# Two-layer modulated convolution and gated-mixer trunk with routed experts

A Trainium2 kernel in Tile, and a series of changes to it. Each change is traced through the code, then its result is given.

The kernel runs two layers over 512 tokens: layer 0 mixes with a 31-tap gated convolution, layer 1 with a three-tap gated mixer, and each is followed by 32 routed experts in 16 passes. Weights arrive through six `ring` tiles: `pump` starts the loads of `todo` in order while `state["out"]` is below 6, `unit()` hands out the oldest tile and `done()` gives its count back. The modulation vectors of `mods[i]` are products of the activated `c` with `ada_w`; `Ada` accumulates them in PSUM on TensorE, `copy()` moves the sums out and `finish()` transposes them and writes eight columns per vector. Most temporaries share the `w2` tag with `NW2 = 21` slots, and PSUM is split into four "a", two "b" and two "c" banks. Tracked reads and writes of the tiles order the engines, while slots are handed out at first writes, in code order within a tag.

## The inputs

The reference program's inputs, by name, type and shape:

~~~text
x: float32 [1, 512, 1024]
c: float32 [1, 1024]
ada_w: float32 [2, 1024, 6144]
ada_b: float32 [2, 6144]
a_w_in: float32 [1, 1024, 2048]
a_b_in: float32 [1, 2048]
a_w_dw: float32 [1, 31, 1024]
a_b_dw: float32 [1, 1024]
a_ln_g: float32 [1, 1024]
a_ln_b: float32 [1, 1024]
a_w_out: float32 [1, 1024, 1024]
a_b_out: float32 [1, 1024]
b_w_in: float32 [1, 1024, 3072]
b_w_dw: float32 [1, 3, 1024]
b_w_out: float32 [1, 1024, 1024]
mix_ln_g: float32 [2, 1024]
mix_ln_b: float32 [2, 1024]
ffn_ln_g: float32 [2, 1024]
ffn_ln_b: float32 [2, 1024]
r_w_group: float32 [2, 1024, 4]
r_b_group: float32 [2, 4]
r_w_expert: float32 [2, 1024, 32]
r_b_expert: float32 [2, 32]
e_w_gate: float32 [2, 32, 1024, 512]
e_w_up: float32 [2, 32, 1024, 512]
e_w_down: float32 [2, 32, 512, 1024]
~~~

## The kernel

This version passes the check below. Parts that the changes do not touch are left out, as marked.

~~~python
from collections import deque
from contextlib import ExitStack
from itertools import zip_longest
import concourse.bass as bass
import concourse.tile as tile
from concourse import mybir
from concourse._compat import with_exitstack
F32 = mybir.dt.float32
F32R = mybir.dt.float32r
BF = mybir.dt.bfloat16
I32 = mybir.dt.int32
AF = mybir.ActivationFunctionType
OP = mybir.AluOpType
AX = mybir.AxisListType
ET = mybir.EngineType
D = 1024
SEQ = 512
KD = 8
NQ = 4
DEPTH = 2
NE = 32
NG = 4
CAP = 64
TAPS = 31
ALPHA = (2.0 * DEPTH) ** 0.25
EPS = 1e-5
RING = 6
NW2 = 21
LAST = 3
BIG = 1e30
FAR = 4096.0
PASSES = ((2, 2), (1, 1, 1, 1), (4,), (2, 2), (3, 1), (2, 2), (4,), (2, 2), (2, 2), (3, 1), (4,), (2, 2), (2, 2),
          (2, 2), (4,), (1, 1, 1, 1))
NP = len(PASSES)
SLOTS = [n for p in PASSES for n in p]
FIRST = [sum(len(p) for p in PASSES[:g]) for g in range(NP)]
RANKS = [-2, -1] + [0] * (NE - 2)
for _r, _p in enumerate(sorted(range(2, NE), key=lambda p: (-SLOTS[p], p))):
    RANKS[_p] = _r
STEPS = (0, 2, 2, 2, 2, 1, 1, 0)
TAPS_PE = (0, 0, 0, 0, 0, 0, 0, 10)
TAPS_G = (12, 12, 12, 12, 12, 11, 11, 6)
@with_exitstack
def trunk_kernel(ctx: ExitStack, tc: tile.TileContext, x, c, ada_w, ada_b, a_w_in, a_b_in, a_w_dw, a_b_dw,
                 a_ln_g, a_ln_b, a_w_out, a_b_out, b_w_in, b_w_dw, b_w_out, mix_ln_g, mix_ln_b, ffn_ln_g,
                 ffn_ln_b, r_w_group, r_b_group, r_w_expert, r_b_expert, e_w_gate, e_w_up, e_w_down, out,
                 dbg=None, stop=None):
    nc = tc.nc
    sb = ctx.enter_context(tc.tile_pool(name="sb", bufs=1))
    pp = ctx.enter_context(tc.tile_pool(name="pp", bufs=1, space=bass.MemoryType.PSUM))
    ctx.enter_context(tc.manual_schedule())
    V, S, G, PE = nc.vector, nc.scalar, nc.gpsimd, nc.tensor
    def T(shape, dt, tag, bufs=1):
        return sb.tile(shape, dt, name=tag, tag=tag, bufs=bufs)
    def W(shape, dt=F32):
        return sb.tile(shape, dt, name="w2", tag="w2", bufs=NW2)
    def M(shape, dt=F32):
        return sb.tile(shape, dt, name="w4", tag="w4", bufs=4)
    PB = {"a": 4, "b": 2, "c": 2}
    def P(tag, shape=(128, 512)):
        return pp.tile(list(shape), F32, name="p" + tag, tag=tag, bufs=PB[tag])
    def bc(ap, shape):
        return ap.to_broadcast(shape)
    todo, have = deque(), deque()
    state = {"out": 0}
    ids = {}
    def pump(n=RING):
        while todo and state["out"] < n:
            have.append(todo.popleft()())
            state["out"] += 1
    def unit():
        return have.popleft()
    def done(n=1):
        state["out"] -= n
        pump()
    def R(shape):
        return sb.tile(shape, F32, name="ring", tag="ring", bufs=RING)
    def u_ada(i, r, kp):
        def f():
            t = R([128, 2, 2048])
            nc.sync.dma_start(t, ada_w[i, kp * 256:(kp + 1) * 256, r * 2048:(r + 1) * 2048]
                              .rearrange("(k p) n -> p k n", p=128))
            return t
        return f
    def u_ada1(i, v, kq):
        def f():
            t = R([128, 4, D])
            w = ada_w[i, kq * 512:(kq + 1) * 512, v * D:(v + 1) * D].rearrange("(k p) n -> p k n", p=128)
            for z in (slice(0, 3), slice(3, 4)) if kq else (slice(0, 4),):
                nc.sync.dma_start(t[:, z], w[:, z])
            return t
        return f
    def u_ain(q):
        def f():
            t = R([128, KD, 2, 256])
            for h in (1, 0):
                nc.sync.dma_start(t[:, :, h, :], a_w_in[0, :, h * D + q * 256:h * D + q * 256 + 256]
                                  .rearrange("(k p) n -> p k n", p=128))
            return t
        return f
    def u_bin(nb):
        def f():
            t = R([128, 3, KD, 128])
            for z, part in enumerate((1, 2, 0)):
                nc.sync.dma_start(t[:, z], b_w_in[0, :, part * D + nb * 128:part * D + nb * 128 + 128]
                                  .rearrange("(k p) n -> p k n", p=128))
            return t
        return f
    def u_out(w, h):
        def f():
            t = R([128, 4, D])
            nc.sync.dma_start(t, w[h * 512:(h + 1) * 512, :].rearrange("(k p) n -> p k n", p=128))
            return t
        return f
    def experts(i, g):
        if g == 0:
            return [slice(0, 1), slice(1, 2)]
        if (i, g) not in ids:
            ids[i, g] = [bass.ds(nc.values_load(ids[i][:1, p:p + 1], engines=[ET.SP], min_val=0, max_val=NE - 1), 1)
                         for p in range(FIRST[g], FIRST[g] + len(PASSES[g]))]
        return ids[i, g]
    def u_gu(i, g, u):
        def f():
            n = 4 // len(PASSES[g])
            t = R([128, 4 // n, n, 2, 512])
            for s, e in enumerate(experts(i, g)):
                for z, w in enumerate((e_w_gate, e_w_up)):
                    nc.sync.dma_start(t[:, s, :, z, :], w[i, e, u * n * 128:(u + 1) * n * 128, :]
                                      .rearrange("o (k p) n -> p (o k) n", p=128))
            return t
        return f
    def u_dn(i, g, u):
        def f():
            n = 4 // len(PASSES[g])
            t = R([128, 4 // n, n, D])
            for s, e in enumerate(experts(i, g)):
                nc.sync.dma_start(t[:, s], e_w_down[i, e, u * n * 128:(u + 1) * n * 128, :]
                                  .rearrange("o (k p) n -> p (o k) n", p=128))
            return t
        return f
    def q_ada(i, r):
        return [u_ada(i, r, kp) for kp in range(4)]
    todo += [u_ada1(0, 1, 0), u_ada1(0, 1, 1), u_ain(0), u_ada1(0, 0, 0), u_ada1(0, 0, 1)]
    rest = deque(q_ada(0, 1) + q_ada(0, 2) + q_ada(1, 0))
    for nb, n in enumerate(STEPS):
        todo += [u_ain(nb // 2)] if nb and nb % 2 == 0 else []
        todo += [rest.popleft() for _ in range(n)]
    for i in range(DEPTH):
        if i == 1:
            todo += [u_bin(nb) for nb in range(3)] + [u_ada1(1, 4, 0), u_ada1(1, 4, 1)] + [u_bin(nb) for nb in range(3, KD)]
        else:
            todo += list(rest)[:-1]
        todo += [u_out((a_w_out, b_w_out)[i][0], h) for h in range(2)]
        todo += [u_ada1(1, 5, 0), u_ada1(1, 5, 1)] if i else list(rest)[-1:] + q_ada(1, 1)
        for g in range(NP):
            n = len(PASSES[g])
            todo += [u_gu(i, g, u) for u in range(2 * n)] + [u_dn(i, g, u) for u in range(n)]
    rows = [W([128, 128]) for _ in range(5)]
    RC = {}
    def prow(E, t, r, ap):
        n = ap.shape[0]
        E.dma_start(rows[t][r:r + n, :], ap)
        return r + n
    r = prow(nc.sync, 0, 0, c.rearrange("o (r p) -> (o r) p", p=128))
    prow(nc.sync, 0, r, ada_b.rearrange("l (r p) -> (l r) p", p=128))
    X = T([128, NQ, D], F32, "X")
    nc.sync.dma_start(X, x[0].rearrange("(q p) d -> p q d", p=128))
    pump(1)
    r = 0
# ... lines 170 to 180 left out
    def half(q, h):
        return X[:, q, h * 512:(h + 1) * 512]
    def load_router(i):
        t = W([128, KD, NG + NE])
        S.dma_start(t[:, :, :NG], r_w_group[i].rearrange("(k p) n -> p k n", p=128))
        S.dma_start(t[:, :, NG:], r_w_expert[i].rearrange("(k p) n -> p k n", p=128))
        return t
    def fold_router(i, rw, aff, off):
        p = P("c")
        for k in range(KD):
            PE.matmul(p[:, :NG + NE], bc(off[:, k:k + 1], [128, 128]), rw[:, k, :], start=k == 0, stop=k == KD - 1)
        V.tensor_add(rb[:, i, :], rb[:, i, :], p[:, :NG + NE])
        V.tensor_mul(rw, rw, bc(aff[:, :, None], [128, KD, NG + NE]))
    IOTA = dict(allow_small_or_imprecise_dtypes=True)
    jp = W([128, 128], I32)
    G.iota(jp, pattern=[[1, 128]], base=0, channel_multiplier=-1)
    ident = T([128, 128], F32, "ident")
    V.tensor_scalar(ident, jp, 0.0, None, op0=OP.is_equal)
    before = T([128, 128], BF, "before")
    V.tensor_scalar(before, jp, 0.0, None, op0=OP.is_gt)
    ones_b = T([128, 128], BF, "ones_b")
    V.memset(ones_b, 1.0)
    mw = W([128, 128])
    V.memset(mw, 1.0 / D)
    few = T([128, 6], F32, "few")
    epst, warm, shb = few[:, 0:1], few[:, 1:2], few[:, 2:6]
    V.memset(epst, EPS)
    U = T([128, KD * SEQ], F32, "RC")
    ut = [U[:, (nb % 4) * 544:(nb % 4) * 544 + TAPS - 1 + SEQ] for nb in range(KD)]
    for nb in range(4):
        G.memset(ut[nb][:, :TAPS - 1], 0.0)
    slot = T([128, 128], F32, "slot")
    G.iota(slot, pattern=[[1, 128]], base=0, channel_multiplier=0, **IOTA)
    rev = T([128, NE], F32, "rev")
    G.iota(rev, pattern=[[-1, NE]], base=NE, channel_multiplier=0, **IOTA)
    lim = T([1, 8], F32, "lim")
    G.iota(lim, pattern=[[CAP, 8]], base=0, channel_multiplier=0, **IOTA)
    ecol = T([NE, 4], F32, "ecol")
    G.iota(ecol[:, 0:1], pattern=[[0, 1]], base=0, channel_multiplier=1, **IOTA)
    V.tensor_scalar(ecol[:, 1:2], ecol[:, 0:1], -1.0, float(NE), op0=OP.mult, op1=OP.add)
    V.tensor_scalar(ecol[:, 2:3], ecol[:, 0:1], 2.0, None, op0=OP.is_ge)
    V.tensor_scalar(ecol[:, 3:4], ecol[:, 0:1], 2.0, 0.0, op0=OP.subtract, op1=OP.min)
# ... lines 223 to 245 left out
    def columns(t, n, dst):
        p = P("b")
        PE.transpose(p[:, :n], rows[t][:n, :], ident[:n, :n])
        V.tensor_copy(dst, p[:, :n])
    def pcol(name, j, n=1):
        return colP[:, RC[name] + j:RC[name] + j + n]
    columns(0, 104, colA)
    cact = T([128, KD], F32, "cact")
    S.activation(cact, colA[:, :KD], AF.Silu)
    cw = W([128, KD, 32])
    V.tensor_copy(cw, bc(cact[:, :, None], [128, KD, 32]))
    mods = [T([128, 48], F32, f"mods{i}") for i in range(DEPTH)]
    class Ada:
        def __init__(self, i, v, tag, n=2):
            self.i, self.v, self.n, self.tag, self.k, self.p = i, v, n, tag, 0, None
        def step(self, n=1):
            for _ in range(n):
                if self.p is None:
                    self.p = P(self.tag, (128, 256 * self.n))
                w = unit()
                c = 256 * self.n
                for kk in range(4 // self.n):
                    for j in range(4):
                        PE.matmul(self.p[32 * j:32 * j + 32, :], cw[:, self.k, :], w[:, kk, j * c:(j + 1) * c],
                                  start=self.k == 0, stop=self.k == KD - 1)
                    self.k += 1
                done()
            return self
        def copy(self):
            self.s = W([128, 256 * self.n])
            S.activation(self.s, self.p, AF.Copy)
            return self
        def finish(self):
            i, s, n = self.i, self.s, 2 * self.n
            q = P(self.tag, (128, 256 * self.n))
            for b in range(n):
                PE.transpose(q[:, b * 128:(b + 1) * 128], s[:, b * 128:(b + 1) * 128], ident)
            o = self.v * 8
            z = slice(o, o + 4 * n)
            V.tensor_add(mods[i][:, z].rearrange("p (j b) -> p b j", b=n),
                         q.rearrange("p (b j r) -> p b j r", b=n, r=32)[:, :, :, 0],
                         colA[:, 8 + i * 48:][:, z].rearrange("p (j b) -> p b j", b=n))
            for v in (1, 2, 4, 5):
                if self.v <= v < self.v + self.n:
                    V.tensor_scalar(mod(i, v), mod(i, v), 1.0, None, op0=OP.add)
    def mod(i, v):
        return mods[i][:, v * 8:v * 8 + 8]
    def affine(g, b, sc, sh):
        a = T([128, KD], F32, "affA", 2)
        o = T([128, KD], F32, "affB", 2)
        V.tensor_mul(a, g, sc)
        V.tensor_mul(o, b, sc)
        V.tensor_add(o, o, sh)
        return a, o
    def row(cols, scale=1.0, tag="b"):
        res = []
        for h in range(2):
            p = P(tag)
            for b in range(4):
                PE.transpose(p[:, b * 128:(b + 1) * 128], bc(cols[:, h * 4 + b:h * 4 + b + 1], [128, 128]), ident)
            res.append(W([128, 512]))
            S.activation(res[h], p, AF.Copy, scale=scale)
        return res
    def split(hi, lo, x, E=None):
        S.activation(hi, x, AF.Copy)
        (E or V).tensor_sub(lo, x, hi.bitcast(F32))
    def mm3(p, ah, al, bh, bl, start, stop):
        PE.matmul(p, ah, bh, start=start, stop=False)
        PE.matmul(p, ah, bl, start=False, stop=False)
        PE.matmul(p, al, bh, start=False, stop=stop)
    def spread(halves, then=None, between=None):
        st = T([128, 2, 6], F32, "bst", 2)
        for h in range(2):
            V.bn_stats(st[:, h, :], halves[h])
            if between and not h:
                between()
        mv = T([128, 4], F32, "mv", 2)
        V.bn_aggr(mv[:, 0:2], st)
        if then:
            then()
        S.activation(mv[:, 2:3], mv[:, 1:2], AF.Sqrt, bias=epst, scale=1.0)
        return mv
    def invert(mv):
        V.reciprocal(mv[:, 2:3], mv[:, 2:3])
        V.tensor_scalar(mv[:, 3:4], mv[:, 0:1], mv[:, 2:3], -1.0, op0=OP.mult, op1=OP.mult)
    def ln(q, then=None):
        mv = spread([half(q, 0), half(q, 1)], then)
        invert(mv)
        for h in range(2):
            if h:
                V.tensor_scalar(half(q, h), half(q, h), mv[:, 2:3], mv[:, 3:4], op0=OP.mult, op1=OP.add)
            else:
                S.activation(half(q, h), half(q, h), AF.Identity, bias=mv[:, 3:4], scale=mv[:, 2:3])
    def to_channels(q, a, o):
        res = []
        for h in range(2):
            p = P("c", (128, 4, 128))
            t = W([128, 4, 128])
            for b in range(4):
                k = h * 4 + b
                PE.transpose(p[:, b, :], X[:, q, k * 128:(k + 1) * 128], ident)
            for b in range(4):
                k = h * 4 + b
                if h == 0:
                    S.activation(t[:, b, :], p[:, b, :], AF.Identity, bias=o[:, k:k + 1], scale=a[:, k:k + 1])
                else:
                    V.tensor_scalar(t[:, b, :], p[:, b, :], a[:, k:k + 1], o[:, k:k + 1], op0=OP.mult, op1=OP.add)
            res.append(t)
        return res
    def scale_rows(q, a, o):
        for h in range(2):
            G.tensor_mul(half(q, h), half(q, h), a[h])
            G.tensor_add(half(q, h), half(q, h), o[h])
    class Out:
        def __init__(self, grow):
            self.w, self.grow, self.ws, self.u, self.ready = [unit(), unit()], grow, {}, {}, -1
        def fold(self, k):
            self.ws[k] = []
            for h in range(2):
                z = self.w[k // 4][:, k % 4, h * 512:(h + 1) * 512]
                G.tensor_mul(z, z, self.grow[h])
                hi = W([128, 512], F32R)
                S.activation(hi, z, AF.Copy)
                self.ws[k].append((hi, W([128, 512], F32R), z))
        def low(self, k):
            self.ready = k
            for hi, lo, z in self.ws[k]:
                V.tensor_sub(lo, z, hi.bitcast(F32))
            if k % 4 == 3:
                done()
        def early(self, k, u):
            t = W([128, 512], F32R), W([128, 512], F32R)
            split(*t, u)
            self.u[k] = t
        def run(self, uT, pre, uh, ul, extra, turn, copies, logits, choose, fill):
            def u(k):
                if k not in self.u:
                    pre(k)
                    S.activation(uh[:, k, :], uT[k // 2][:, k % 2, :], AF.Copy)
            def u_low(k):
                if k not in self.u:
                    V.tensor_sub(ul[:, k, :], uT[k // 2][:, k % 2, :], uh[:, k, :].bitcast(F32))
                    self.u[k] = uh[:, k, :], ul[:, k, :]
            def prod(k, q, halves=(0, 1)):
                qs = slice(q * 128, (q + 1) * 128)
                ukh, ukl = self.u[k]
                for h in halves:
                    mm3(acc[q, h], ukh[:, qs], ukl[:, qs], *self.ws[k][h][:2], start=k == 0, stop=k == KD - 1)
# ... lines 394 to 444 left out
    for k in range(KD):
# ... lines 446 to 450 left out
        else:
            V.tensor_copy(xT[k // 2][:, k % 2, :], p)
    Ada(0, 1, "b", 1).step(2).copy().finish()
    hT = T([128, KD, SEQ], F32, "RB")
    for k in range(KD):
        if k % 3 == 2:
            S.activation(hT[:, k, :], xT[k // 2][:, k % 2, :], AF.Copy, scale=mod(0, 1)[:, k:k + 1])
        else:
            V.tensor_scalar(hT[:, k, :], xT[k // 2][:, k % 2, :], mod(0, 1)[:, k:k + 1], None, op0=OP.mult)
    def columns_of_taps():
        for t, n, dst in ((1, n1, colP), (2, 128, dwc[:, :128]), (3, 120, dwc[:, 128:]), (4, 24, dwb)):
            columns(t, n, dst)
    class Shift:
        def spread(self):
            self.c = W([128, KD, 32])
            V.tensor_copy(self.c, bc(mod(0, 0)[:, :, None], [128, KD, 32]))
        def step(self, w):
            p = P("b", (128, 128))
            for k in range(KD):
                for j in range(4):
                    PE.matmul(p[32 * j:32 * j + 32, :], self.c[:, k, :], w[:, k, j // 2, j % 2 * 128:j % 2 * 128 + 128],
                              start=k == 0, stop=k == KD - 1)
            self.s = W([128, 128])
            S.activation(self.s, p, AF.Copy)
        def finish(self):
            q = P("b", (128, 128))
            PE.transpose(q, self.s, ident)
            V.tensor_add(shb.rearrange("p (h e) -> p h e", h=2), q.rearrange("p (h e r) -> p h e r", h=2, r=32)[:, :, :, 0],
                         pcol("b_in", 0, 16).rearrange("p (h e) -> p h e", h=2)[:, :, :2])
    uT = [M([128, 2, SEQ]) for _ in range(4)]
    vt = [uT[k // 2][:, k % 2, :] for k in range(KD)]
    def conv(nb):
        u = ut[nb]
        def src(j):
            return u[:, j:j + SEQ], dwc[:, j * 8 + nb:j * 8 + nb + 1]
        ne, ng = TAPS_PE[nb], TAPS_G[nb]
        vp = W([128, 512])
        for j in range(ng):
            a, wj = src(j)
            z = W([128, 512]) if j else vp
            S.activation(z, a, AF.Copy, scale=wj)
            if j:
                G.tensor_add(vp, vp, z)
        if ne:
            pe = P("a")
            for j in range(ne):
                PE.matmul(pe, diag[nb][j // 4][:, j % 4, :], src(ng + j)[0], start=j == 0, stop=j == ne - 1)
        acc = [P("b"), P("b")]
        for n, j in enumerate(range(ng + ne, TAPS)):
            a, wj = src(j)
            if n == 1 and nb >= 2:
                V.scalar_tensor_tensor(acc[n], a, wj, m0, op0=OP.mult, op1=OP.subtract)
            elif n < 2:
                V.tensor_scalar(acc[n], a, wj, 0.0 if n else pcol("b_dw", nb), op0=OP.mult, op1=OP.add)
            else:
                V.scalar_tensor_tensor(acc[n % 2], a, wj, acc[n % 2], op0=OP.mult, op1=OP.add)
        if nb == KD - 1:
            V.tensor_add(vp, vp, acc[1])
            V.tensor_add(vp, vp, pe)
            V.tensor_add(vt[nb], vp, acc[0])
        else:
            t = W([128, 512])
            V.tensor_copy(t, acc[1])
            V.tensor_add(t, t, acc[0])
            if ne:
                V.tensor_add(t, t, pe)
            G.tensor_add(vt[nb], vp, t)
    diag = {}
    def build_diag(nb):
        diag[nb] = [W([128, 4, 128]) for _ in range(0, TAPS_PE[nb], 4)]
        for j in range(TAPS_PE[nb]):
            t = TAPS_G[nb] + j
            S.activation(diag[nb][j // 4][:, j % 4, :], ident, AF.Copy, scale=dwc[:, t * 8 + nb:t * 8 + nb + 1])
    def moments(k):
        sq = W([128, 512])
        S.activation(sq, vt[k], AF.Square)
        for z, src in enumerate((vt[k], sq)):
            for q in range(NQ):
                PE.matmul(pm[32 * q:32 * q + 32, z, :], mw[:, 32 * q:32 * q + 32], src[:, q * 128:(q + 1) * 128],
                          start=k == 0 and z == 0, stop=k == KD - 1 and z == 1)
    def gate(nb):
        pg, pa = pga[nb]
        b = shb if nb < 2 else pcol("b_in", 0, 16)
        sg = W([128, 512])
        S.activation(sg, pg, AF.Sigmoid, bias=b[:, 2 + nb:3 + nb] if nb < 2 else b[:, 8 + nb:9 + nb], scale=1.0)
        V.scalar_tensor_tensor(ut[nb][:, TAPS - 1:], pa, b[:, nb:nb + 1], sg, op0=OP.add, op1=OP.mult)
    first, share, pga = Ada(0, 0, "b", 1), Shift(), {}
    rounds = [Ada(0, 2, "c"), Ada(0, 4, "c"), Ada(1, 0, "c")]
    full = None
    w = None
    for nb in range(KD):
        if nb % 2 == 0:
            w = unit()
        s = slice((nb % 2) * 128, (nb % 2) * 128 + 128)
        pg, pa = pga[nb] = P("a"), P("a")
        for p, h in ((pg, 1), (pa, 0)):
            for k in range(KD):
                PE.matmul(p, w[:, k, h, s], hT[:, k, :], start=k == 0, stop=k == KD - 1)
                if nb == 1 and h:
                    if k == 1:
                        first.finish()
                        share.spread()
                    elif k == 3:
                        share.step(w)
                    elif k == 6:
                        share.finish()
                        gate(0)
                        conv(0)
            if nb == 0:
                first.step()
                if not h:
                    first.copy()
                    columns_of_taps()
            if h and full:
                full.finish()
                full = None
        if nb == 1:
# ... lines 568 to 571 left out
        if nb % 2 == 1:
            done()
        if nb == 2:
            p = P("c")
            PE.matmul(p, mw, vt[0], start=True, stop=True)
            m0 = W([128, 512])
            S.activation(m0, p, AF.Copy, scale=float(KD))
        if nb > 2:
            moments(nb - 3)
        if nb == 6:
            rw = load_router(0)
        if nb == 5:
            build_diag(6)
            build_diag(7)
        if nb:
            conv(nb)
        if nb == 2:
            for k in range(2):
                V.tensor_sub(vt[k], vt[k], m0)
            pm = P("c", (128, 2, 128))
        rounds[0].step(STEPS[nb])
        if rounds[0].k == KD:
            full = rounds.pop(0).copy()
        if nb == 3:
            grow = row(mod(0, 2), tag="a")
            gbc = T([128, KD], F32, "cact")
            V.scalar_tensor_tensor(gbc, pcol("b_out", 0, 8), 1.0 / ALPHA, mod(0, 2), op0=OP.mult, op1=OP.mult)
        if nb == 4:
            gb = row(gbc, tag="a")
    pick = W([128, NQ, 128])
    G.memset(pick, 0.0)
    for q in range(NQ):
        G.memset(pick[32 * q:32 * q + 1, q, :], 1.0)
    moments(KD - 3)
    moments(KD - 2)
    rnd = rounds[0]
    moments(KD - 1)
    S.activation(warm, epst, AF.Sqrt)
    mm = W([128, 4, 128])
    S.activation(mm[:, 0], pm[:, 0], AF.Square)
    V.tensor_copy(mm[:, 1], pm[:, 0])
    V.tensor_sub(mm[:, 0], pm[:, 1], mm[:, 0])
    S.activation(mm[:, 2], mm[:, 0], AF.Sqrt, bias=epst, scale=1.0)
    S.activation(warm, epst, AF.Silu)
    V.reciprocal(mm[:, 2], mm[:, 2])
    V.scalar_tensor_tensor(mm[:, 3], mm[:, 1], -1.0, mm[:, 2], op0=OP.mult, op1=OP.mult)
    rnd.step()
    aff, off = affine(pcol("mg", 0, 8), pcol("mb", 0, 8), mod(0, 4), mod(0, 3))
    res = Out(grow)
    res.fold(0)
    rsb = [W([128, 512]) for _ in range(2)]
    for z in range(2):
        pr = P("a")
        for q in range(NQ):
            PE.matmul(pr[:, q * 128:(q + 1) * 128], pick[:, q, :], mm[:, 2 + z], start=True, stop=True)
        if z:
            V.tensor_copy(rsb[z], pr)
        else:
            S.activation(rsb[z], pr, AF.Copy)
    fold_router(0, rw, aff, off)
    rnd.step()
    def add_bias(q):
        for h in range(2):
            G.tensor_add(half(q, h), half(q, h), gb[h])
    def conv_norm(k):
        V.tensor_mul(vt[k], vt[k], rsb[0])
        V.tensor_add(vt[k], vt[k], rsb[1])
        S.activation(vt[k], vt[k], AF.Silu, bias=pcol("ln_b", k), scale=pcol("ln_g", k))
    pre = conv_norm
    for i in range(DEPTH):
        small = W([128, 512])
        def part(o, *shape):
            n = 1
            for d in shape:
                n *= d
            t = small[:, o:o + n]
            return t if len(shape) == 1 else t.rearrange("p (a b) -> p a b", a=shape[0])
        go, ge = part(144, NQ, NG), part(160, NQ, NG)
        m1, m2, w1, kk = [part(176 + 16 * n, NQ, NG) for n in range(4)]
        gm, gw, kg = [part(240 + 4 * n, NQ) for n in range(3)]
        O = T([128, NQ, NE], BF, "r_O")
        rest = T([128, NQ], F32, "rest")
        nh, nl = T([128, KD, SEQ], F32R, "RB"), T([128, KD, SEQ], F32R, "RC")
        flex = Ada(1, 5, "c", 1) if i else Ada(1, 2, "c")
        hr = {}
        def turn(q):
            hr[q] = [P("b", (128, 4, 128)) for _ in range(2)]
            for k in range(KD):
                PE.transpose(hr[q][k // 4][:, k % 4, :], X[:, q, k * 128:(k + 1) * 128], ident)
        def copies(q):
            for h in range(2):
                t = W([128, 4, 128])
                if h and q == NQ - 1:
                    V.tensor_copy(t, hr[q][h])
                else:
                    S.activation(t, hr[q][h], AF.Copy)
                hr[q][h] = t
        def logits(q):
            p = P("a")
            for k in range(KD):
                PE.matmul(p[:, :3 * (NG + NE)].rearrange("p (r n) -> p r n", r=3), hr[q][k // 4][:, k % 4, :],
                          bc(rw[:, k, None, :], [128, 3, NG + NE]), start=k == 0, stop=k == KD - 1)
            V.tensor_add(Lg[:, q, :], p[:, :NG], rb[:, i, :NG])
            V.tensor_add(Ew[:, q, :], p[:, NG:NG + NE], rb[:, i, NG:])
# ... lines 676 to 678 left out
        Fl = lambda t: t.rearrange("p a b -> p (a b)")
        def first_max(dst, m, src, kk):
            sh = list(src.shape)
            V.tensor_reduce(m, src, axis=AX.X, op=OP.max)
            yield
            V.tensor_tensor(dst, src, bc(m[:, :, None], sh), op=OP.is_equal)
            yield
            V.tensor_mul(dst, dst, bc(rev[:, None, NE - sh[2]:], sh))
            yield
            V.tensor_reduce(kk, dst, axis=AX.X, op=OP.max)
            yield
            V.tensor_tensor(dst, dst, bc(kk[:, :, None], sh), op=OP.is_equal)
        def choose():
            for _ in zip_longest(first_max(e1, Fl(m1), El, Fl(kk)), first_max(go, gm, Lg, kg)):
                pass
            V.scalar_tensor_tensor(Ew, o1, -BIG, Ew, op0=OP.mult, op1=OP.add)
            for _ in first_max(e2, Fl(m2), El, Fl(kk)):
                pass
            V.tensor_add(O, o1, o2)
            V.tensor_mul(by_group(O), by_group(O), bc(go[:, :, :, None], [128, NQ, NG, NE // NG]))
        def by_group(t):
            return t.rearrange("p q (g e) -> p q g e", g=NG)
        res.run(uT, pre, nh, nl, None if i else add_bias, turn, copies, logits, choose, flex)
        for q in range(NQ):
            qs = slice(q * 128, (q + 1) * 128)
# ... lines 704 to 711 left out
        for q in range(NQ):
            for j in range(q):
                PE.matmul(pos[:, q, :NE], ones_b, O[:, j, :], start=j == 0, stop=False)
            PE.matmul(pos[:, q, :NE], before, O[:, q, :], start=q == 0, stop=True)
        flex.step(flex.n - 1).copy()
        VW = W([128, 2, NQ, NE])
        V.scalar_tensor_tensor(VW[:, 0], pos[:, :, :NE], FAR, O, op0=OP.add, op1=OP.mult)
        V.tensor_scalar(VW[:, 0], VW[:, 0], -FAR, None, op0=OP.add)
        def hits(dst, e):
            V.tensor_tensor(dst, bc(slot[:, None, :dst.shape[2]], dst.shape), bc(e[:, :, None], dst.shape),
                            op=OP.is_equal)
        def onehot(t, g, at):
            o = s = 0
            while s < len(PASSES[g]):
                n = PASSES[g].count(PASSES[g][s])
                c = 32 * PASSES[g][s]
                e = FIRST[g] + s
                sh = [128, t.shape[1], n, c]
                V.tensor_tensor(t[:, :, o:o + n * c].rearrange("p q (n c) -> p q n c", c=c),
                                bc(slot[:, None, None, :c], sh), bc(at[:, :, e:e + n, None], sh), op=OP.is_equal)
                s += n
                o += n * c
        def single(g, at, dt):
            t = W([128, NQ, 128], dt)
            onehot(t, g, at)
            return t, None
        def pair(Q, at):
            if Q == NP // 2:
                return single(NP - 1, at, F32R)
            t = [W([128, 2, 256], F32R) for _ in range(2)]
            for h in range(2):
                for j in range(2):
                    onehot(t[h][:, :, j * 128:j * 128 + 128], 2 * Q - 1 + j, at[:, 2 * h:2 * h + 2])
            return t
        def oh(Q, q, j=None):
            if ohs[Q][1] is None:
                return ohs[Q][0][:, q, :]
            r = ohs[Q][q // 2][:, q % 2, :]
            return r if j is None else r[:, j * 128:j * 128 + 128]
        def xe(Q, k, j=None):
            r = xes[Q][k // 4][:, k % 4, :]
            return r if j is None or Q % (NP // 2) == 0 else r[:, j * 128:j * 128 + 128]
# ... lines 754 to 785 left out
        def by_expert(z):
            p = P("a")
            for q in range(NQ):
                PE.transpose(p[:NE, q * 128:(q + 1) * 128], VW[:, z, q, :], ident)
            t = W([NE, 512])
            S.activation(t, p[:NE, :], AF.Copy)
            return t
        def by_place(t, tag):
            p = P("a", (128, NQ, 128))
            for q in range(NQ):
                PE.matmul(p[:, q, :NE], t[:, q * 128:(q + 1) * 128], perm, start=True, stop=True)
            d = T([128, NQ, NE], F32, tag)
            V.tensor_copy(d, p[:, :, :NE])
            return d
# ... lines 800 to 825 left out
        def counts():
            nbs = W([1, NE + 1])
            V.tensor_reduce(nbs[:, :NE], nbf[:, 1], axis=AX.X, op=OP.add)
            V.tensor_reduce(nbs[:, NE:], nbs[:, :NE], axis=AX.X, op=OP.max)
            V.tensor_copy(nbi, nbs)
        def cmat(ohq, C=None):
            p = P("c")
            for q in range(NQ):
                PE.transpose(p[:, q * 128:(q + 1) * 128], ohq(q), ident)
            if C is None:
                C = W([128, 512], F32R)
            S.activation(C, p, AF.Copy)
            return C
# ... lines 839 to 850 left out
        def add_out(q, d, p):
            V.tensor_add(half(q, d), half(q, d), p)
        def combine(pend, j):
            if pend is not None:
                C, ys = pend
                q, d = divmod(j, 2)
                p = P("b")
                for z in range(2):
                    PE.matmul(p, C[:, q * 128:(q + 1) * 128], ys[d][z], start=z == 0, stop=z == 1)
                add_out(q, d, p)
        def block(e, rest, eid, tiles):
            (C, yh, yl, oh), (xa, xb), ox, wt = tiles
            t = oh.rearrange("p (q c) -> p q c", q=NQ)
# ... lines 864 to 912 left out
        def blocks(j):
            return nc.values_load(nbi[:1, j:j + 1], min_val=0, max_val=SEQ // CAP)
# ... lines 915 to 929 left out
        def residual(q, tag):
            sums[q] = [P(tag), P(tag)]
            for d in range(2):
                PE.matmul(sums[q][d], ident, half(q, d), start=True, stop=False)
        pend = None
        for g, kind in enumerate(PASSES):
# ... lines 936 to 946 left out
            for k in range(KD):
# ... lines 948 to 976 left out
                if k == 5 and g:
                    ws = slot_weights(ohq, FIRST[g], kind)
                    C = cmat(ohq)
# ... lines 980 to 985 left out
            def ahead(n):
                if Q < NP // 2:
                    first = g == max(0, 2 * Q - 1)
                    if first and n == 0:
                        xes.append([M([128, 4, 256]) if Q + 1 < NP // 2 else W([128, 4, 128]) for _ in range(2)])
                    for k0 in (2 * n,) if Q == 0 else (4 * j + 2 * n,):
                        gather(Q + 1, k0)
            ahead(0)
# ... lines 994 to 1000 left out
            for f in range(4):
                if f % per == 0:
                    w = unit()
                order = [(d, s) for d in range(2) for s in range(ns)]
                if g == NP - 1 and f == 3:
                    order.sort(key=lambda t: t[1])
                for d, s in order:
# ... lines 1008 to 1010 left out
                if f % per == per - 1:
                    done()
                    if g == 0:
                        if f < per:
                            GF = row(mod(i, 5))
# ... lines 1016 to 1018 left out
                            C = cmat(ohq)
                        else:
                            ws = slot_weights(ohq, FIRST[g], kind)
                            ahead(3)
                if g == NP - 1 and f < 2 + i:
                    residual(f, ("ba", "bca")[i][f])
            ys = [W([128, 512]) for _ in range(2)]
            for d in range(2):
                V.scalar_tensor_tensor(ys[d], pd[d], ws, GF[d], op0=OP.mult, op1=OP.mult)
            for d in range(2):
                y = W([128, 512], F32R), W([128, 512], F32R)
                split(*y, ys[d])
                ys[d] = y
            pend = (C, ys)
            if j == 1 and Q + 2 <= NP // 2:
                ohs.append(pair(Q + 2, Vd))
        if dbg is not None and stop == f"moe{i}":
            for j in range(8):
                combine(pend, j)
# ... lines 1038 to 1041 left out
        def total(q):
            for d in range(2):
                for z in range(2):
                    PE.matmul(sums[q][d], C[:, q * 128:(q + 1) * 128], ys[d][z], start=False, stop=z == 1)
        if i == DEPTH - 1:
            for n in range(NQ + 1):
# ... lines 1048 to 1056 left out
                for h in range(2):
                    t = half(q, h)
                    if h == 0 or q == NQ - 1:
                        V.scalar_tensor_tensor(t, sums[q][h], mv[:, 0:1], arow[h], op0=OP.subtract, op1=OP.mult)
                        V.scalar_tensor_tensor(t, t, mv[:, 2:3], brow[h], op0=OP.mult, op1=OP.add)
                    else:
                        S.activation(t, sums[q][h], AF.Identity, bias=mv[:, 3:4], scale=mv[:, 2:3])
                        G.tensor_mul(t, t, arow[h])
                        G.tensor_add(t, t, brow[h])
                    nc.sync.dma_start(out[0, q * 128:(q + 1) * 128, h * 512:(h + 1) * 512], t)
            break
        aff, off = nxt_aff
        hh = T([128, KD, SEQ], F32R, "RB")
        hl = T([128, KD, SEQ], F32R, "RC")
        uT = [M([128, 2, SEQ]) for _ in range(4)]
        rnd = Ada(1, 4, "c", 1)
        def channels(q):
            ch[q] = to_channels(q, aff, off)
        def parts_of(q):
            qs = slice(q * 128, (q + 1) * 128)
            for h, t in enumerate(ch[q]):
                split(hh[:, 4 * h:4 * h + 4, qs], hl[:, 4 * h:4 * h + 4, qs], t, G)
        def weights(w, parts, E=None):
            res = []
            for z, h in parts:
                s = W([128, 4, 128], F32R), W([128, 4, 128], F32R)
                split(*s, w[:, z, 4 * h:4 * h + 4, :], E)
                res.append(s)
            return res
        def products(z, qs):
            for k in range(KD):
                wh, wl = ws[2 * z + k // 4]
                mm3(pw[z][:, qs], wh[:, k % 4, :], wl[:, k % 4, :], hh[:, k, qs], hl[:, k, qs], start=k == 0,
                    stop=k == KD - 1)
        parts = [(z, h) for z in range(3) for h in range(2)]
        ch, pw, ws = {}, [], []
        w = unit()
        def normalize(q):
            mv = mvs[q]
            invert(mv)
            for h in range(2):
                S.activation(half(q, h), sums[q][h], AF.Identity, bias=mv[:, 3:4], scale=mv[:, 2:3])
        def plain(z, q):
            if z == len(pw):
                pw.append(P("a"))
            for k in range(KD):
                PE.matmul(pw[z][:, q * 128:(q + 1) * 128], w[:, z, k, :], ch[q][k // 4][:, k % 4, :], start=k == 0,
                          stop=k == KD - 1)
# ... lines 1105 to 1131 left out
        plain(2, 2)
        parts_of(2)
        parts_of(3)
        plain(0, 3)
        plain(1, 3)
        plain(2, 3)
        done()
        for nb in range(KD):
            if nb:
                ws = nxt
                pw = [P("a") for _ in range(3)]
                for z in range(3):
                    products(z, slice(0, 512))
            if nb + 1 < KD:
                nxt = weights(unit(), parts)
                done()
            if nb == 1:
                rnd.step(2).copy()
            if nb == 1:
                arow, brow = row(pcol("fg", 0, 8), tag="b"), row(pcol("fb", 0, 8), tag="b")
                for q in range(NQ):
                    scale_rows(q, arow, brow)
            if nb == 2:
                rnd.finish()
            if nb == 3:
                grow = row(mod(1, 2), tag="c")
            if nb == KD - 2:
                rw = load_router(1)
            if nb == KD - 1:
                aff, off = affine(pcol("mg", 8, 8), pcol("mb", 8, 8), mod(1, 4), mod(1, 3))
                fold_router(1, rw, aff, off)
                res = Out(grow)
                for k in range(2):
                    res.fold(k)
                    res.low(k)
                    res.early(k, uT[0][:, k, :])
            sg = W([128, 512])
            S.activation(sg, pw[0], AF.Copy)
            u = W([128, SEQ])
            V.tensor_mul(u, sg, pw[1])
            t = W([128, 512])
            V.tensor_scalar(t, u, dwb[:, 16 + nb:17 + nb], None, op0=OP.mult)
            for j in (1, 2):
                V.scalar_tensor_tensor(t[:, j:], u[:, :SEQ - j], dwb[:, (2 - j) * 8 + nb:(2 - j) * 8 + nb + 1], t[:, j:],
                                       op0=OP.mult, op1=OP.add)
            V.tensor_mul(uT[nb // 2][:, nb % 2, :], t, pw[2])
        pre = lambda k: None
_INS = ['x', 'c', 'ada_w', 'ada_b', 'a_w_in', 'a_b_in', 'a_w_dw', 'a_b_dw', 'a_ln_g', 'a_ln_b', 'a_w_out', 'a_b_out',
        'b_w_in', 'b_w_dw', 'b_w_out', 'mix_ln_g', 'mix_ln_b', 'ffn_ln_g', 'ffn_ln_b', 'r_w_group', 'r_b_group',
        'r_w_expert', 'r_b_expert', 'e_w_gate', 'e_w_up', 'e_w_down']
_OUTS = [((1, 512, 1024), 'float32')]
def kernel(**inputs):
# ... lines 1184 to 1190 left out
    for name in _INS:
        a = _np.ascontiguousarray(inputs[name])
        arrays[f"in_{name}_dram"] = a
        args.append(nc.dram_tensor(f"in_{name}_dram", a.shape, _mybir.dt.from_np(a.dtype), kind="ExternalInput").ap())
    for i, (shape, dtype) in enumerate(_OUTS):
        dt = _mybir.dt.from_np(_np.dtype(dtype))
        args.append(nc.dram_tensor(f"out_{i}_dram", shape, dt, kind="ExternalOutput").ap())
# ... lines 1198 to 1203 left out
~~~

## The check

Each version is built for the chip and then run in the instruction-level simulator with its race detector on. The run must end, and the outputs must be finite and agree with the reference within bounds. A version can fail by a data race (a PSUM bank conflict among them), a semaphore race, a deadlock, NaN or inf, wrong values, a read of memory that it has not written, or a refusal by the build. The simulator fills memory that was never written with NaN and refuses most reads of bytes that still belong to an earlier tile. Tile gives a tile its slot at its first write; tiles of one tag take their slots in the order in which the code first writes them, while other ready work may be reordered; a deadlock over slots is found when the kernel is built.

## Change 1, to the kernel above

~~~diff
--- before.py
+++ after.py
@@ -37,7 +37,7 @@
 RANKS = [-2, -1] + [0] * (NE - 2)
 for _r, _p in enumerate(sorted(range(2, NE), key=lambda p: (-SLOTS[p], p))):
     RANKS[_p] = _r
-STEPS = (0, 2, 2, 2, 2, 1, 1, 0)
+STEPS = (0, 1, 1, 1, 1, 1, 1, 0)
 TAPS_PE = (0, 0, 0, 0, 0, 0, 0, 10)
 TAPS_G = (12, 12, 12, 12, 12, 11, 11, 6)
 @with_exitstack
@@ -141,17 +141,19 @@
     def q_ada(i, r):
         return [u_ada(i, r, kp) for kp in range(4)]
     todo += [u_ada1(0, 1, 0), u_ada1(0, 1, 1), u_ain(0), u_ada1(0, 0, 0), u_ada1(0, 0, 1)]
-    rest = deque(q_ada(0, 1) + q_ada(0, 2) + q_ada(1, 0))
+    rest = deque(q_ada(0, 1) + [u_ada1(0, v, kq) for v in (4, 5) for kq in range(2)])
     for nb, n in enumerate(STEPS):
         todo += [u_ain(nb // 2)] if nb and nb % 2 == 0 else []
         todo += [rest.popleft() for _ in range(n)]
     for i in range(DEPTH):
         if i == 1:
-            todo += [u_bin(nb) for nb in range(3)] + [u_ada1(1, 4, 0), u_ada1(1, 4, 1)] + [u_bin(nb) for nb in range(3, KD)]
+            todo += [u_bin(nb) for nb in range(2)]
+            for nb in range(2, KD):
+                todo += [u_bin(nb), u_ada1(1, 1 + nb // 2, nb % 2)]
         else:
             todo += list(rest)[:-1]
         todo += [u_out((a_w_out, b_w_out)[i][0], h) for h in range(2)]
-        todo += [u_ada1(1, 5, 0), u_ada1(1, 5, 1)] if i else list(rest)[-1:] + q_ada(1, 1)
+        todo += [u_ada1(1, 5, 0), u_ada1(1, 5, 1)] if i else list(rest)[-1:] + q_ada(1, 0)
         for g in range(NP):
             n = len(PASSES[g])
             todo += [u_gu(i, g, u) for u in range(2 * n)] + [u_dn(i, g, u) for u in range(n)]
@@ -202,6 +204,8 @@
     V.memset(ones_b, 1.0)
     mw = W([128, 128])
     V.memset(mw, 1.0 / D)
+    ones = T([128, 32], F32, "ones")
+    V.memset(ones, 1.0)
     few = T([128, 6], F32, "few")
     epst, warm, shb = few[:, 0:1], few[:, 1:2], few[:, 2:6]
     V.memset(epst, EPS)
@@ -288,6 +292,29 @@
             for v in (1, 2, 4, 5):
                 if self.v <= v < self.v + self.n:
                     V.tensor_scalar(mod(i, v), mod(i, v), 1.0, None, op0=OP.add)
+    class AdaV(Ada):
+        def __init__(self, i, v, tag, room):
+            super().__init__(i, v, tag, 1)
+            self.acc, self.s = (room[:, 0], room[:, 1]), room[:, 2, :256]
+        def step(self):
+            w = unit()
+            for kk in range(4):
+                for h in range(2):
+                    src, a = w[:, kk, h * 512:(h + 1) * 512], self.acc[h]
+                    if self.k == 0:
+                        V.tensor_scalar(a, src, cact[:, :1], None, op0=OP.mult)
+                    else:
+                        V.scalar_tensor_tensor(a, src, cact[:, self.k:self.k + 1], a, op0=OP.mult, op1=OP.add)
+                self.k += 1
+            done()
+            return self
+        def copy(self):
+            self.p = P(self.tag, (128, 256))
+            for j in range(4):
+                PE.matmul(self.p[32 * j:32 * j + 32, :], ones, self.acc[j // 2][:, j % 2 * 256:j % 2 * 256 + 256],
+                          start=True, stop=True)
+            S.activation(self.s, self.p, AF.Copy)
+            return self
     def mod(i, v):
         return mods[i][:, v * 8:v * 8 + 8]
     def affine(g, b, sc, sh):
@@ -535,7 +562,7 @@
         S.activation(sg, pg, AF.Sigmoid, bias=b[:, 2 + nb:3 + nb] if nb < 2 else b[:, 8 + nb:9 + nb], scale=1.0)
         V.scalar_tensor_tensor(ut[nb][:, TAPS - 1:], pa, b[:, nb:nb + 1], sg, op0=OP.add, op1=OP.mult)
     first, share, pga = Ada(0, 0, "b", 1), Shift(), {}
-    rounds = [Ada(0, 2, "c"), Ada(0, 4, "c"), Ada(1, 0, "c")]
+    rounds = [Ada(0, 2, "c"), Ada(0, 4, "c", 1), Ada(0, 5, "c", 1)]
     full = None
     w = None
     for nb in range(KD):
@@ -592,11 +619,11 @@
         rounds[0].step(STEPS[nb])
         if rounds[0].k == KD:
             full = rounds.pop(0).copy()
-        if nb == 3:
+        if nb == 5:
             grow = row(mod(0, 2), tag="a")
-            gbc = T([128, KD], F32, "cact")
+            gbc = T([128, KD], F32, "gbc")
             V.scalar_tensor_tensor(gbc, pcol("b_out", 0, 8), 1.0 / ALPHA, mod(0, 2), op0=OP.mult, op1=OP.mult)
-        if nb == 4:
+        if nb == 6:
             gb = row(gbc, tag="a")
     pick = W([128, NQ, 128])
     G.memset(pick, 0.0)
@@ -652,7 +679,7 @@
         O = T([128, NQ, NE], BF, "r_O")
         rest = T([128, NQ], F32, "rest")
         nh, nl = T([128, KD, SEQ], F32R, "RB"), T([128, KD, SEQ], F32R, "RC")
-        flex = Ada(1, 5, "c", 1) if i else Ada(1, 2, "c")
+        flex = Ada(1, 5, "c", 1) if i else Ada(1, 0, "c")
         hr = {}
         def turn(q):
             hr[q] = [P("b", (128, 4, 128)) for _ in range(2)]
@@ -1069,7 +1096,6 @@
         hh = T([128, KD, SEQ], F32R, "RB")
         hl = T([128, KD, SEQ], F32R, "RC")
         uT = [M([128, 2, SEQ]) for _ in range(4)]
-        rnd = Ada(1, 4, "c", 1)
         def channels(q):
             ch[q] = to_channels(q, aff, off)
         def parts_of(q):
@@ -1144,15 +1170,23 @@
                     products(z, slice(0, 512))
             if nb + 1 < KD:
                 nxt = weights(unit(), parts)
+                if nb == 0:
+                    state["out"] += 1
                 done()
-            if nb == 1:
-                rnd.step(2).copy()
+                if nb == 0:
+                    room = R([128, 8, 512])
+            if nb > 1 and nb % 2:
+                rnd.copy().finish()
+                if nb == KD - 1:
+                    done()
+            if 0 < nb < KD - 1:
+                if nb % 2:
+                    rnd = AdaV(1, 2 + nb // 2, "c", room[:, 3 * (nb // 2 % 2):])
+                rnd.step()
             if nb == 1:
                 arow, brow = row(pcol("fg", 0, 8), tag="b"), row(pcol("fb", 0, 8), tag="b")
                 for q in range(NQ):
                     scale_rows(q, arow, brow)
-            if nb == 2:
-                rnd.finish()
             if nb == 3:
                 grow = row(mod(1, 2), tag="c")
             if nb == KD - 2:
~~~

The change thins the modulation steps of layer 0's convolution loop and moves layer 1's vectors 2 and 3 into the `nb` loop, where `AdaV` accumulates vectors 2 to 4 on VectorE in a ring tile, `room`. Two things are to be checked: whether the order of `todo` matches every `unit()` call while `room` counts in `state["out"]`, and whether each `mod(i, v)` is finished before `row` or `affine` reads it.

`rest` holds eight units: four of `q_ada(0, 1)`, then two halves each of vectors 4 and 5. `STEPS` pops six, and the remaining one, two `u_out` and one match `rnd.step()`, `Out`, `rnd.step()`; `flex` meets `q_ada(1, 0)`. In layer 1 `u_bin(2)` to `u_bin(7)` each precede one `u_ada1` half, and trips 1 to 6 call `weights(unit(), parts)`, then `rnd.step()`. The orders agree. At `nb == 0` the count goes 6, 7, 6, so nothing is pumped. Trip 1 pumps one load, which leaves five unread loads; `room`, first written in `step`, takes the sixth slot from `u_bin(2)`, whose reads in `weights` stand earlier. Trip 7 returns the count after `finish()`.

`Ada(0, 2, "c")` reaches `k == 8` at `nb == 4` and finishes inside trip 5, above `grow`. `Ada(0, 4, "c", 1)` finishes inside trip 7, before `affine`. The `AdaV` objects for vectors 2, 3 and 4 finish at trips 3, 5 and 7, above `row(mod(1, 2), tag="c")` and `affine`. Vectors 0 and 1 of layer 1 come from layer 0's `flex`, whose `copy()` stands above the expert passes and `aff, off = nxt_aff`. `gbc` has its own tag, so `cact` survives for `AdaV`.

Verdict: it passes the check.

Result: the version passed the check.

## Change 2, on top of change 1

~~~diff
--- before.py
+++ after.py
@@ -293,9 +293,9 @@
                 if self.v <= v < self.v + self.n:
                     V.tensor_scalar(mod(i, v), mod(i, v), 1.0, None, op0=OP.add)
     class AdaV(Ada):
-        def __init__(self, i, v, tag, room):
+        def __init__(self, i, v, tag, acc):
             super().__init__(i, v, tag, 1)
-            self.acc, self.s = (room[:, 0], room[:, 1]), room[:, 2, :256]
+            self.acc = acc
         def step(self):
             w = unit()
             for kk in range(4):
@@ -313,8 +313,7 @@
             for j in range(4):
                 PE.matmul(self.p[32 * j:32 * j + 32, :], ones, self.acc[j // 2][:, j % 2 * 256:j % 2 * 256 + 256],
                           start=True, stop=True)
-            S.activation(self.s, self.p, AF.Copy)
-            return self
+            return super().copy()
     def mod(i, v):
         return mods[i][:, v * 8:v * 8 + 8]
     def affine(g, b, sc, sh):
@@ -1170,18 +1169,12 @@
                     products(z, slice(0, 512))
             if nb + 1 < KD:
                 nxt = weights(unit(), parts)
-                if nb == 0:
-                    state["out"] += 1
                 done()
-                if nb == 0:
-                    room = R([128, 8, 512])
             if nb > 1 and nb % 2:
                 rnd.copy().finish()
-                if nb == KD - 1:
-                    done()
             if 0 < nb < KD - 1:
                 if nb % 2:
-                    rnd = AdaV(1, 2 + nb // 2, "c", room[:, 3 * (nb // 2 % 2):])
+                    rnd = AdaV(1, 2 + nb // 2, "c", [W([128, 512]) for _ in range(2)])
                 rnd.step()
             if nb == 1:
                 arow, brow = row(pcol("fg", 0, 8), tag="b"), row(pcol("fb", 0, 8), tag="b")
~~~

The change takes the `AdaV` accumulators out of the ring tile `room` and into two `W` tiles per vector, and stages the copy in another `W` tile through `super().copy()`. Two things are to be checked: whether the `w2` tag's `NW2` slots cover these tiles beside `nxt` and the others live in the loop, and whether `state["out"]` still matches the ring tiles held once the reservation is gone.

`weights` makes six parts of two tiles, so `nxt` holds 12 of the 21 `w2` slots, and `cw`, which layer 1's `flex` still reads, holds one. Trip 1 adds two accumulators, four tiles of `arow` and `brow`, and `sg`, `u`, `t`: 22 if none were released, but `scale_rows` reads the four before `sg` is written. At the copy of trip 3 there are these 13, two accumulators and `self.s`, which is 16. Trip 6 adds to its 13 the two accumulators, two of `grow`, one of `rw` and `sg`, `u`, `t`: 21. At trip 7 `products` has already read the last 12. The tiles that must give way at each first write have all their readers earlier in the code, so no wait points forward.

The removed lines are a pair: `state["out"] += 1` at trip 0 and the additional `done()` at trip 7. What remains is one `done()` for each `weights(unit(), parts)` and one inside each `step`, both after the reads of the tile. The count therefore equals the loads outstanding, at most six on six `ring` slots, and the order of `todo` is untouched.

Verdict: it passes the check.

Result: the version passed the check.

## Change 3, on top of change 2

~~~diff
--- before.py
+++ after.py
@@ -618,7 +618,7 @@
         rounds[0].step(STEPS[nb])
         if rounds[0].k == KD:
             full = rounds.pop(0).copy()
-        if nb == 5:
+        if nb == 3:
             grow = row(mod(0, 2), tag="a")
             gbc = T([128, KD], F32, "gbc")
             V.scalar_tensor_tensor(gbc, pcol("b_out", 0, 8), 1.0 / ALPHA, mod(0, 2), op0=OP.mult, op1=OP.mult)
~~~

The change builds `grow` and `gbc` at `nb == 3` instead of `nb == 5` in layer 0's convolution loop. Two things are to be checked: whether the two `w2` tiles of `grow` and its "a" PSUM tiles find slots at the new place, and whether `finish()` of `Ada(0, 2, "c")` has written `mod(0, 2)` before `row` and `gbc` read it.

`row` takes two `P("a")` tiles and two `W` tiles. The trip's own `pg, pa` occupy two of the four "a" banks, which leaves two for `row`, and each is emptied at once by `S.activation(res[h], p, AF.Copy, scale=scale)`. In `w2` the tiles held across trips here are `mw`, `cw`, `dwc` and `m0`, so `grow` makes six of 21. The first place holds.

`Ada(0, 2, "c")` has `n = 2`, so each step covers two of eight `k` blocks. `STEPS` gives it one step at each of trips 1, 2, 3 and 4. At trip 3 its `k` is 6; `copy()` follows at trip 4 and `full.finish()` inside trip 5. `row(mod(0, 2), tag="a")` thus reads columns 16 to 23 of `mods[0]` two trips before anything writes them.

They hold the fill value NaN. The Trainium skill's TensorE page describes a transpose as a matmul against an identity, and the source is one NaN column broadcast to 128, so four transposes fill the whole 128 by 512 "a" tile with NaN. `gbc` reads the same columns, but later.

Verdict: it produces NaN or inf.

Result: the version produced NaN or inf.

~~~text
NonfiniteError: pa_823 has 65536 nan elements, 100%
~~~

## Change 4, on top of change 1

~~~diff
--- before.py
+++ after.py
@@ -1180,6 +1180,9 @@
                 if nb == KD - 1:
                     done()
             if 0 < nb < KD - 1:
+                if nb == 1:
+                    state["out"] += 1
+                    room = R([128, 8, 512])
                 if nb % 2:
                     rnd = AdaV(1, 2 + nb // 2, "c", room[:, 3 * (nb // 2 % 2):])
                 rnd.step()
~~~

The change adds one more to `state["out"]` at `nb == 1` and rebinds `room` to a second tile from `R`. Two things are to be checked: whether `have` holds a tile at every later `unit()` with the raised count, and whether the two `room` tiles together leave enough `ring` slots for the loads still to be written.

At `nb == 0` the count goes 6, 7, 6 with five loads in `have`. At `nb == 1` `weights` takes one, `done()` pumps one, and the added line raises the count from 6 to 7. `rnd.step()` takes a load and its `done()` brings the count to 6 without pumping: four loads remain in `have`, two counts stand for `room` tiles. Each of trips 2 to 6 takes and returns one load at a time. The single `done()` at trip 7 leaves one count unreturned, so at most five loads are outstanding from then on. `Out` takes two of them, leaving three, and the printed `flex` and down-projection sites hold one at a time.

The tile bound to `room` at `nb == 0` is now written by no line: the name is rebound before the first `AdaV` is built. A slot is given at first write, so that tile takes none. When `step` first writes the second `room`, five unread loads hold five slots, and the sixth comes from `u_bin(2)`, whose reads in `weights` stand earlier in the code. The wait is always satisfied.

Verdict: it passes the check.

Result: the version passed the check.

## Change 5, on top of change 2

~~~diff
--- before.py
+++ after.py
@@ -1180,6 +1180,8 @@
                 arow, brow = row(pcol("fg", 0, 8), tag="b"), row(pcol("fb", 0, 8), tag="b")
                 for q in range(NQ):
                     scale_rows(q, arow, brow)
+            if nb > 1 and nb % 2:
+                rnd.copy().finish()
             if nb == 3:
                 grow = row(mod(1, 2), tag="c")
             if nb == KD - 2:
~~~

The change adds a second `rnd.copy().finish()` at odd `nb` above 1, after the loop's `rnd.step()`. Two things are to be checked: whether every reader of `mods[1]` sees a value made from all eight `k` blocks, with 1.0 added once where due, and whether the extra `w2` and "c" tiles get slots without a wait on a later release.

At trip 3 the first `copy().finish()` completes vector 2; `rnd` then becomes the `AdaV` of vector 3 with `k == 4` after its step. The added call writes `mod(1, 3)` from half the blocks, and trip 5 overwrites it from all eight. Likewise trip 5 writes a half-made `mod(1, 4)`, which trip 7 replaces. At trip 7 no new `AdaV` is made, so the added call repeats the full vector 4. Each `finish()` first writes the columns with `V.tensor_add(mods[i][:, z]...`, which replaces them, so the 1.0 is present once. The readers are `row(mod(1, 2), tag="c")` at trip 3 and `affine` at trip 7, both below these calls, and neither sees a partial value.

Each added call takes one `w2` tile and two "c" tiles. At trip 3 `nxt` holds 12 slots, `cw` one, the accumulators two and `self.s` one: 16 of 21; at trip 5 `grow` makes it 18. At trip 7 `products` has consumed its 12. Of the "c" tiles, the first is read by the copy's activation and the second by `finish()`'s `V.tensor_add`, so both banks are free before the next `P("c")` is needed.

Verdict: it passes the check.

Result: the version passed the check.

## Change 6, on top of change 1

~~~diff
--- before.py
+++ after.py
@@ -679,7 +679,7 @@
         O = T([128, NQ, NE], BF, "r_O")
         rest = T([128, NQ], F32, "rest")
         nh, nl = T([128, KD, SEQ], F32R, "RB"), T([128, KD, SEQ], F32R, "RC")
-        flex = Ada(1, 5, "c", 1) if i else Ada(1, 0, "c")
+        flex = Ada(1, 5, "c", 1) if i else Ada(1, 2, "c")
         hr = {}
         def turn(q):
             hr[q] = [P("b", (128, 4, 128)) for _ in range(2)]
~~~

The change makes layer 0's `flex` an `Ada(1, 2, "c")` in place of `Ada(1, 0, "c")`, and leaves `todo` as it was. Two things are to be checked: whether the units that `flex` consumes hold the columns of the vectors it writes, and whether `mod(1, 0)` and `mod(1, 1)` are written before layer 1 reads them.

`todo` gives layer 0's `flex` the four units of `q_ada(1, 0)`, columns 0 to 2047 of `ada_w[1]`, which belong to vectors 0 and 1. `Ada(1, 2, "c")` also takes four units, so the ring count agrees, but its `self.v` is 2: the sums go to columns 16 to 31 of `mods[1]`. Those values are wrong yet harmless, since the `AdaV` objects rewrite vector 2 at trip 3 and vector 3 at trip 5, before `row(mod(1, 2), tag="c")` and `affine` read them.

Columns 0 to 15 of `mods[1]` are another matter. `first`, `rounds` and the early `Ada(0, 1, "b", 1)` write `mods[0]` only; `AdaV` covers vectors 2, 3 and 4; layer 1's `flex` covers 5. With `flex` at 2, no object is left for vectors 0 and 1.

They are layer 1's shift and scale, needed in the pair that `aff, off = nxt_aff` unpacks for `to_channels(q, aff, off)`. The call that makes the pair is among the lines left out; `affine` returns such a pair and reads its `sc` and `sh` on VectorE, and here that is a read of `mods[1]` bytes that nothing has written.

Verdict: it reads memory that it has not written, or goes out of bounds.

Result: the version read memory that it had not written, or went out of bounds.

~~~text
RuntimeError: Attempt to read data for sbuf tensor mods1_230 (id: 43) accessed memory that's uninitialized
~~~

## Change 7, to the kernel above

~~~diff
--- before.py
+++ after.py
@@ -652,7 +652,7 @@
         O = T([128, NQ, NE], BF, "r_O")
         rest = T([128, NQ], F32, "rest")
         nh, nl = T([128, KD, SEQ], F32R, "RB"), T([128, KD, SEQ], F32R, "RC")
-        flex = Ada(1, 5, "c", 1) if i else Ada(1, 2, "c")
+        flex = Ada(1, 5, "c", 1) if i else Ada(1, 0, "c")
         hr = {}
         def turn(q):
             hr[q] = [P("b", (128, 4, 128)) for _ in range(2)]
~~~

The change makes layer 0's `flex` an `Ada(1, 0, "c")` in place of `Ada(1, 2, "c")`, while `todo` and `rounds` stay as they are. Two things are to be checked: whether `mod(1, 2)` and `mod(1, 3)` are written before `row` and `affine` read them, and whether `mod(1, 0)` and `mod(1, 1)` hold sums of their own `ada_w` columns when layer 1 reads them.

Layer 0's `rounds` ends with `Ada(1, 0, "c")`, which already writes vectors 0 and 1 of `mods[1]`. `flex` was the object for vectors 2 and 3; layer 1's `rnd = Ada(1, 4, "c", 1)` covers 4 and its `flex` covers 5. With `flex` now at 0, columns 16 to 31 of `mods[1]` have no writer. At `nb == 3` of layer 1, `grow = row(mod(1, 2), tag="c")` transposes columns 16 to 23, broadcast to 128 wide. They hold the NaN fill, so all of the 128 by 512 "c" tile becomes NaN.

The four units that `flex` consumes are still `q_ada(1, 1)`, columns 2048 to 4095 of `ada_w[1]`. Their sums land in `mod(1, 0)` and `mod(1, 1)`, which therefore receive values of other columns. That is a second fault, but its numbers are finite, and wrong finite values usually show only when the outputs are compared at the end.

The NaN of `row` is met first. `affine` would read the unwritten `mod(1, 3)` too, but not until `nb == KD - 1`, four trips later.

Verdict: it produces NaN or inf.

Result: the version produced NaN or inf.

~~~text
NonfiniteError: pc_12032 has 65536 nan elements, 100%
~~~
